# A change to a kernel

A Trainium2 kernel in raw Bass. Each change is traced through the code before it is run; then its result is given, and at the end why.

## The inputs

From the reference program:

~~~python
D_MODEL = 1024
BATCH = 1
SEQ = 512
DEPTH = 2
GRID_W = 64
CTX_LEN = 256
HEAD_DIM = 64
ATTN_DIM = D_MODEL // 2
N_Q_HEADS = ATTN_DIM // HEAD_DIM
N_KV_HEADS = N_Q_HEADS // 4
Q_PER_KV = N_Q_HEADS // N_KV_HEADS
KV_DIM = N_KV_HEADS * HEAD_DIM
GMLP_DIM = D_MODEL - ATTN_DIM
GMLP_GROUP_DIM = 128
N_GMLP_GROUPS = GMLP_DIM // GMLP_GROUP_DIM
CHUNK = 128
MIX_DIM = ATTN_DIM + GMLP_DIM
IN_DIM = ATTN_DIM + 2 * KV_DIM + 2 * GMLP_DIM
FF_DIM = 4 * D_MODEL
Q_BLOCK = 128
ROPE_THETA = 10000.0
EPS = 1e-6
N_MOD = 6
D_MIX = 1024
MLA_HEADS = 6
MLA_Q_RANK = 256
MLA_KV_RANK = 128
MLA_NOPE = 64
MLA_ROPE = 32
MLA_V = 64
POOL_WINDOWS = (2, 4, 8, 16)
POOL_GROUP = 64
POOL_WIDTH = POOL_GROUP * len(POOL_WINDOWS)
FOX_HEADS = 6
FOX_HEAD_DIM = 64
FOX_GATE_BIAS_INIT = 2.0
BLOCK_Q = 128
D_FF = 2816
IN_Q_A = MLA_Q_RANK
IN_KV_A = MLA_KV_RANK
IN_K_ROPE = MLA_ROPE
IN_POOL = POOL_WIDTH
IN_FOX_QKV = 3 * FOX_HEADS * FOX_HEAD_DIM
IN_FOX_F = FOX_HEADS
_drawn_inputs = setup_inputs
def setup_inputs(seed=0):
    out = dict(first_inputs(seed))
    for name, value in second_inputs(seed + 1).items():
        if name != "x":
            out[name + "_2"] = value
    return out
def setup_inputs(seed=0):
    import zlib
    import numpy as np
    out = dict(_drawn_inputs(seed))
    spreads = {}
    factors = {'ctx': 3.222,
     'norm1_g': 4.04,
     'q_norm_g': 8.0,
     'k_norm_g': 8.0,
     'gmlp_norm_g': 6.942,
     'b_spatial': 7.113,
     'norm2_g': 2.79,
     'ffn1_norm_2': 8.0,
     'mix_norm_2': 7.382,
     'q_a_norm_2': 8.0,
     'kv_a_norm_2': 21.626,
     'pool_scale_2': 8.0,
     'ffn2_norm_2': 8.0,
     'final_norm_2': 7.877}
    for name, (base, spread) in spreads.items():
        noise = np.random.default_rng([zlib.crc32(name.encode()), seed]).standard_normal(out[name].shape)
        drawn = base * np.exp(spread * noise) if base else spread * noise
        out[name] = __import__('jax').numpy.asarray(drawn.astype(out[name].dtype))
    for name, factor in factors.items():
        out[name] = (out[name] * factor).astype(out[name].dtype)
    return out
~~~

## The kernel

This version passes the check below. Parts that the changes do not touch are left out, as marked.

~~~python
import math
import numpy as np
import concourse.bass as bass
from concourse import mybir
F32 = mybir.dt.float32
F32R = mybir.dt.float32r
ALU = mybir.AluOpType
ACT = mybir.ActivationFunctionType
AX = mybir.AxisListType
P = 128
D = 1024
KD = D // P
T = 512
C = 256
TT = T // P
CT = C // P
EPS = 1e-6
L = 2
# ... lines 19 to 79 left out
def build_program(nc, a, out):
    from contextlib import ExitStack
    ctx = ExitStack()
    with ctx:
        slab = ctx.enter_context(nc.sbuf_tensor("slab", [P, 53120], F32))
        at = [nc.sbuf_base - 53120 * 4]
# ... lines 86 to 150 left out
        ps = ctx.enter_context(nc.psum_tensor("ps", [P, 8 * BANK], F32))
        ident = konst[:, K_IDENT:K_IDENT + P]
        def bank(b, n=BANK):
            return ps[:, b * BANK:b * BANK + n]
# ... lines 155 to 163 left out
        W = {"lat": T, "ctx": C}
        names = ("w_hi w_lo chunk_done z_taken gate_taken up_taken silu_ready relu_ready t_ready mid_hi mid_lo r_taken "
                 "sq_done sq_part sq_last rs_col rs_diag rs_cast sumsq sum_ready root_ready rstd_ready norm_t h_hi h_lo "
                 "warm_zero mod_used mod_taken mod_turned mod_added fd_free macc msum madd ws_turned ws_copied g_turned g_var g_root g_rs g_hat g_mixed gm_s gm_t gm_hi gm_lo "
                 "k_ms k_root k_rs k_n q_ms q_sum q_root q_rs q_rot q_fin k_his k_los q_his q_los v_turned v_copied "
# ... lines 169 to 173 left out
        dma_names = ("w_loaded0 w_loaded1 mod_loaded0 mod_loaded1 mod_loaded2 mod_loaded3 fd_loaded0 fd_loaded1 fd_loaded2 "
                     "ctx_loaded konst_loaded rows_loaded "
                     "x_loaded rope_loaded ws_loaded rf_loaded mla_loaded bd_loaded stored").split()
        S = {n: ctx.enter_context(nc.semaphore(n)) for n in names + dma_names}
# ... lines 178 to 182 left out
        for n in ("z_taken", "r_taken", "t_ready", "relu_ready", "mid_lo"):
# ... lines 184 to 196 left out
            def at(self, name, k):
                return self.base[name] + k
# ... lines 199 to 201 left out
            counts = dict(rs_col=1, rs_diag=sum(W[s] // P for s in sets), rs_cast=len(sets)) if compact else dict(rstd_ready=n)
            Stage("norm", dict(counts, sum_ready=1, root_ready=n, norm_t=KD * len(sets), h_hi=KD * len(sets),
                               h_lo=KD * len(sets)), sets=sets, a_col=a_col, b_col=b_col, to_h=to_h, block2=block2, compact=compact)
        def col(r):
            return lambda s, m: pc[:, r + m:r + m + 1]
        def no_shift(s, m):
            return zero_col[:, 0:1]
        Stage("setup", {})
        Stage("mod", {})
        for l in range(L):
            both = ("lat", "ctx")
            more = both if l < L - 1 else ("lat",)
            def a_col(i, l=l):
                return lambda s, m: gains[:, l, i, 0 if s == "lat" else 1, m:m + 1]
            def b_col(i, l=l):
                return lambda s, m: modv[:, l, 24 * i + m, (0 if s == "lat" else 1):(1 if s == "lat" else 2)]
            def gate(i, l=l):
# ... lines 219 to 225 stand in the diff
            for s in more[::-1]:
                nq = W[s] // P
                keys = C + T if s == "lat" else C
                U = 8 * nq
                groups = U * (2 if keys > BANK else 1)
                n_prep = 6 if s == "lat" else 8
                Stage("attention", dict(s_ready=U, s_max=U, p_exp=U, p_inv=U, p_norm=U, p_turned=groups, q_his=n_prep, q_los=n_prep,
                                        pt_act=groups // 2, pt_dve=groups // 2, pv_done=U // 2,
                                        ao_hi=4, ao_lo=4, gm_hi=4 * len(more) * (s == "lat"), gm_lo=4 * len(more) * (s == "lat")),
                      first=True, s=s, l=l, nq=nq, heads=8, qk=heads_qk, ahead=ahead, leads=s != "lat", last_keys=s == more[-1],
                      gm=[(s2, g) for s2 in more for g in range(4)] if s == "lat" else [])
                ahead = stages[-1]
            Stage("linear_r", dict(r_taken=8, sumsq=1, sq_part=1, sq_last=len(more)), 8, src="w_out", l=l, sets=more, gate=gate(0), group=None,
                  final=True, kt=KD, prep=None, block2=False)
            add_norm(more, a_col(1), b_col(1))
            for g in range(FF1_GROUPS):
                Stage("linear_sqrelu", dict(relu_ready=8, t_ready=8, mid_hi=8, mid_lo=8), 8, l=l, sets=more, group=g)
                last = g == FF1_GROUPS - 1
                ends = last and l == L - 1
                split_sq = len(more) * (last and not ends)
                Stage("linear_r", dict(r_taken=8, sumsq=1 * last, norm_t=8 * ends, h_hi=8 * ends, h_lo=8 * ends,
                                       sq_part=int(split_sq > 0), sq_last=split_sq), 8,
                      src="w_ff2", l=l, sets=more, gate=gate(1), group=g, final=last, kt=KD,
                      prep=(R_F1, hh_lat, hl_lat) if ends else None, block2=ends)
        lat = ("lat",)
        for l in range(L):
# ... lines 252 to 255 left out
            for part in ("ffn1", "mix", "ffn2"):
                if part == "mix":
                    Stage("linear_z2", dict(z_taken=16, sum_ready=1, root_ready=1, rstd_ready=1), 16, l=l, sets=lat)
# ... lines 259 to 264 left out
                    U = 12 * TT
                    Stage("attention", dict(s_ready=U, s_max=U, p_exp=U, p_inv=U, p_norm=U, p_turned=U, q_his=20, q_los=20, sel_done=6, o_zero=4, c_rows=4, c_lo=4, pt_act=U,
                                            pv_done=U // 2, ao_hi=6, ao_lo=6),
                          first=False, s="lat", l=l, nq=TT, heads=12, mixer=mixer, z2=z2, ahead=None, leads=False)
# ... lines 269 to 288 left out
        Stage("finish", dict(sum_ready=1, root_ready=1, rs_col=1, y_turned=1, y_copied=TT, y_scaled=TT))
# ... lines 290 to 317 left out
        for st in stages:
# ... lines 319 to 327 left out
        def feeds(st):
            return id(st) in feed_ends
# ... lines 330 to 362 left out
        k_rs = {"lat": scr[:, 5888:6400], "ctx": scr[:, 6400:6656]}
        def squares(t, s):
            if t == 2:
                return zt(4, s)
            if t == 3:
                return scr[:, 7424:7936] if s == "lat" else zt(5, s)
            if s == "lat":
                return scr[:, 9472:9984] if t == 1 else scr[:, 8960:9472]
            return scr[:, 256:512] if t == 1 else scr[:, 0:256]
        def z1_taken(t):
            return Z1_TILES.index(t) + 1
        def among_units(st, u):
            if not (st.first and st.last_keys):
                return None
            return ({1: "sums", 2: "biases", 3: "k0", 4: "hi", 5: "k1", 6: "rotate", 7: "turn", 8: "lo"} if st.l == 0 else
                    {1: "turn", 4: "k0", 6: "k1", 7: "hi", 9: "lo"}).get(u)
        def g_bank(g, s):
# ... lines 380 to 388 stand in the diff
        def q_scale(st, u):
            hd, qt = unit(st, u)
            t = qt + (TT if st.s == "ctx" else 0)
            return rq[:, t, hd:hd + 1]
        k_all = scr[:, 5120:5888]
        v_all = scr[:, 6656:7424].rearrange("p (t f) -> p t f", t=6)
        wq_b = scr[:, 0:1536].rearrange("p (k h m) -> p k h m", k=2, h=MLA_H)
        wkv_b = scr[:, 11392:12160].rearrange("p (a h f) -> p a h f", a=2, h=MLA_H)
        mla_kt = [scr[:, 1920 + 512 * i:2432 + 512 * i] for i in range(6)]
        mla_qt = [scr[:, 4992 + 512 * i:5504 + 512 * i] for i in range(6)]
        mla_sq = [scr[:, 8064 + 512 * i:8576 + 512 * i] for i in range(3)]
        mla_rs = [scr[:, 9600 + 512 * i:10112 + 512 * i] for i in range(2)]
        mla_tb = z[:, 10240:10752]
        pool_bd = scr[:, 11136:11392].rearrange("p (j m) -> p j m", j=2)
        ctx_hi, ctx_lo = ctx_scr[:, 0:2048], ctx_scr[:, 2048:4096]
        pool_a = ctx_lo[:, 0:1024].rearrange("p (j t) -> p j t", j=2)
        pool_b = ctx_lo[:, 1024:2048].rearrange("p (j t) -> p j t", j=2)
# ... lines 406 to 413 left out
        def att_pt(st, u, c0, c1):
            p0 = (8960 + 768 * (u % 4)) if st.first else 9088 + 512 * (u % 4)
            return scr[:, p0 + c0:p0 + c1]
# ... lines 417 to 465 left out
            return found
        def on_act(st, i):
            return i % 2 == 0 if st.first else True
        def copies(st, i, act):
            return sum(on_act(st, j) == act for j in range(i))
        def units_of(st):
            return st.heads * st.nq
        def steps(st, more):
            return range(units_of(st) + (0 if st.leads else more))
        def older(st, u, back):
            if u >= back:
                return (st, u - back) if u - back < units_of(st) else (None, 0)
            before = st.ahead
            if before and u - back + units_of(before) >= 0:
                return before, u - back + units_of(before)
            return None, 0
        def lag(st):
# ... lines 483 to 494 stand in the diff
            if r not in at:
                return None
            hd = 2 * pair + 2 + at.index(r)
            if st.first:
                if hd < st.heads:
                    return st.s, hd
                return ("lat", hd - st.heads) if st.s == "ctx" else None
            return hd if hd < st.heads else None
        def low_behind(st):
            return 2 if st.nq > 2 else 1
        def q_rows(s, hd):
            r = 64 * (hd % 2)
            q = q_hl[hd % 4]
            return zt(hd // 2, s)[r:r + 64, :], q[r:r + 64, 0:W[s]], q[64 - r:128 - r, 0:W[s]]
        def scr_tile(a0):
            return scr_r[:, a0:a0 + T]
        def split2(hd):
# ... lines 512 to 541 left out
        S_WIDE = 32
# ... lines 543 to 547 left out
        def next_split(u):
            if u < 0:
                return None
            c = 16 if u == S_WIDE - 1 else chunk_ends(u) and chunk_ends(u) + 1
# ... lines 552 to 577 left out
        with nc.Block() as block:
            @block.sync
            def _(sp):
# ... lines 581 to 613 left out
                for st in stages:
                    if st.kind == "setup":
# ... lines 616 to 619 left out
                        for t in range(TT):
                            sp.dma_start(z[:, t * D:(t + 1) * D], a["x"][0, t * P:(t + 1) * P, :]).then_inc(S["x_loaded"], 16)
                        mod_load(0)
                        for t in range(CT):
                            sp.dma_start(z[:, (TT + t) * D:(TT + t + 1) * D], a["ctx"][0, t * P:(t + 1) * P, :]
# ... lines 625 to 632 left out
                    elif st.kind == "linear_z":
# ... lines 634 to 637 left out
                        for c in range(2 if st.l == 0 else 0, st.chunks):
                            load_chunk(st, c, c % 2, KD, w[:, :, Z1_TILES[c] * P:(Z1_TILES[c] + 1) * P])
                            if c == 3:
                                if st.chunk0:
                                    sp.wait_ge(S["chunk_done"], st.chunk0)
                                sp.dma_start(ws_raw[:, :, :], a["w_spatial"][st.l].rearrange("g p q -> p g q")
                                             ).then_inc(S["ws_loaded"], 16)
                                for g in range(4):
                                    sp.dma_start(ws_bias[:, g, :], a["b_spatial"][st.l, g:g + 1, :].to_broadcast([P, P])
                                                 ).then_inc(S["ws_loaded"], 16)
                            if feeds(st):
                                load_pieces(st, c - 2)
                    elif st.kind == "linear_z2":
# ... lines 651 to 654 left out
                        for c in range(16):
# ... lines 656 to 679 left out
                            else:
                                t = Z2_TILES[c]
                                c0 = 128 * t if t < 3 else 416 + 128 * (t - 3)
                                load_chunk(st, c, c % 2, KD, w[:, :, c0:c0 + P])
                    elif st.kind == "linear_r":
# ... lines 685 to 687 left out
                        if feeds(st):
# ... lines 689 to 691 left out
                    elif st.kind == "linear_sqrelu":
                        w = rows_of(a["w_ff1"][st.l], 0, KD)
                        if feeds(st):
# ... lines 695 to 703 left out
                    elif st.kind == "finish":
                        for t in range(TT):
# ... lines 706 to 709 left out
                        sp.wait_ge(S["stored"], 16 * TT)
            @block.tensor
            def _(pe):
# ... lines 713 to 804 left out
                def column_sums(n, b):
                    pe.wait_ge(S["macc"], n + 1)
                    l, blk = feed_blocks[n]
                    for m in range(4):
                        for c in range(conds_of(l, blk)):
                            mm = nc.tensor.matmul(bank(b)[:, 2 * m + c:2 * m + c + 1], feed_acc(n, c)[:, m * P:(m + 1) * P],
                                                  one_col[:], start=True, stop=True)
                    mm.then_inc(S["msum"], 1)
# ... lines 813 to 821 left out
                def sums_of(st, banks, name):
                    if feeds(st):
                        pe.wait_ge(S[name], st.at(name, 7))
                        for n, b in zip(feed_ends[id(st)], banks):
                            if turned_sums(n):
                                turn_sums(st, n, name)
                            else:
                                column_sums(n, b)
# ... lines 830 to 836 left out
                def beside_units(st, u):
                    z2, mx = st.z2, st.mixer
                    c, part = chunk_of(u), u % PART
                    if c < len(Z2_TILES):
                        if part == 0:
                            pe.wait_ge(S["w_lo"], z2.chunk0 + c + 1)
                            pe.wait_ge(S["z_taken"], z2.at("z_taken", max(c, Z2_AHEAD - 1) if c > Z2_AHEAD else Z2_AHEAD - 1))
# ... lines 844 to 847 left out
                    if u == 1:
                        pe.wait_ge(S["z_taken"], z2.at("z_taken", Z2_AHEAD))
# ... lines 850 to 869 left out
                    if u in (19, 22, 25):
# ... lines 871 to 875 left out
                        for t in range(TT):
                            mm = nc.tensor.transpose(bank(1)[:, t * P:(t + 1) * P], zt(11 + j)[:, t * P:(t + 1) * P], ident)
                        mm.then_inc(S["fox_vt"], 1)
                    if u == S_WIDE - 2:
# ... lines 880 to 883 left out
                def rotate(i):
                    nc.tensor.matmul(bank(7), konst[:, K_ROT64:K_ROT64 + P], zt(i), start=True, stop=True
                                     ).then_inc(S["q_rot"], 1)
# ... lines 887 to 898 left out
                for st in stages:
                    if st.kind == "setup":
# ... lines 901 to 904 left out
                        def turn_x(i0, i1):
                            for i in range(i0, i1):
# ... lines 907 to 913 left out
                        pe.wait_ge(S["x_loaded"], 16 * TT)
                        turn_x(0, 2 * TT)
# ... lines 916 to 919 left out
                    elif st.kind == "mod":
# ... lines 921 to 938 left out
                        turn_x(2 * TT, 2 * (TT + CT))
                        block(1)
                        pe.wait_ge(S["x_copied"], 2 * (TT + CT))
# ... lines 942 to 954 left out
                    elif st.kind == "norm":
# ... lines 956 to 962 left out
                        if not feeds(linear[[x.chunk0 for x in linear].index(st.chunk0) - 1]):
# ... lines 964 to 977 left out
                    elif st.kind == "linear_z":
                        def free(c, s):
                            pe.wait_ge(S["z_taken"], c + (st.at("z_taken", 0) + s - 1))
                        def chunk(c, name):
                            hi, lo = h[name]
                            def before(k):
                                n = KD * (name == "ctx") + k + 1
                                pe.wait_ge(S["h_lo"], st.at("h_lo", n - 2 * KD))
                            return products(bank(up_banks[name] + c % 2, W[name]), c % 2, KD, hi, lo, W[name],
                                            before if c == 0 else None)
                        def g_turn(j):
                            for i, s, t in g_tiles(j, st.more):
                                mm = nc.tensor.transpose(g_bank(i, s)[:, t * P:(t + 1) * P], zt(10 + i, s)[:, t * P:(t + 1) * P], ident)
                            mm.then_inc(S["g_turned"], 1)
                        def g_mix(j):
                            pe.wait_ge(S["g_hat"], st.at("g_hat", j + 1))
                            for i, s, t in g_tiles(j, st.more):
# ... lines 995 to 1005 stand in the diff
                        for c in range(2):
                            pe.wait_ge(S["w_lo"], st.chunk0 + c + 1)
                            free(c, 0)
                        product_pair([bank(c, T) for c in range(2)], KD, hh_lat, hl_lat, T,
                                     lambda k: pe.wait_ge(S["h_lo"], st.at("h_lo", k + 1 - 2 * KD)))
                        for c, name in [(0, "ctx"), (1, "ctx")] + [(c, s) for c in range(2, 14) for s in st.more]:
                            if name == "lat":
                                pe.wait_ge(S["w_lo"], st.chunk0 + c + 1)
                                free(c, 0)
                            mm = chunk(c, name)
                            if name != (st.sets if c < 2 else st.more)[-1]:
                                continue
                            mm.then_inc(S["chunk_done"], 1)
                            if c == 2:
                                pe.wait_ge(S["z_taken"], st.at("z_taken", 2))
                                for s, b in (("lat", 2), ("ctx", 3)):
                                    mm = nc.tensor.matmul(bank(b, W[s]), konst[:, K_AVG64:K_AVG64 + P], squares(4, s),
                                                          start=True, stop=True)
                                mm.then_inc(S["k_ms"], 1)
                                for s, b in (("lat", 6), ("ctx", 7)):
                                    for t in range(W[s] // P):
                                        mm = nc.tensor.transpose(bank(b)[:, t * P:(t + 1) * P], zt(5, s)[:, t * P:(t + 1) * P], ident)
                                mm.then_inc(S["v_turned"], 1)
                            if c == 4:
                                pe.wait_ge(S["k_root"], st.at("k_root", 1))
                                pe.wait_ge(S["v_copied"], st.at("v_copied", 1))
                                pe.wait_ge(S["ws_loaded"], st.at("ws_loaded", 80))
                                for g in range(4):
                                    mm = nc.tensor.transpose(bank(2)[:, g * P:(g + 1) * P], ws_raw[:, g, :], ident)
                                mm.then_inc(S["ws_turned"], 1)
                                if feeds(st):
                                    column_sums(0, 7)
                            if c == 5:
                                pe.wait_ge(S["ws_copied"], st.at("ws_copied", 1))
                                g_turn(0)
                            if c == 6:
                                if feeds(st):
# ... lines 1043 to 1072 stand in the diff
                                pe.wait_ge(S["q_fin"], st.at("q_fin", 3))
                                rotate(2)
                        if not feeds(st):
                            pe.wait_ge(S["q_fin"], st.at("q_fin", 4))
                            rotate(3)
                    elif st.kind == "linear_z2":
                        mx = st.mixer
                        def h_ready(k):
                            pe.wait_ge(S["h_lo"], st.at("h_lo", k + 1 - KD))
                        for c in range(Z2_AHEAD):
                            pe.wait_ge(S["w_lo"], st.chunk0 + c + 1)
                            pe.wait_ge(S["z_taken"], st.at("z_taken", c - 1))
                            products(bank(c % 2), c % 2, KD, hh_lat, hl_lat, T, h_ready if c == 0 else None
                                     ).then_inc(S["chunk_done"], 1)
                            if c == 0:
                                norm_sum(st, {"lat": 4})
                            if c == 2:
# ... lines 1090 to 1129 left out
                    elif st.kind == "linear_r":
# ... lines 1131 to 1158 left out
                        elif tail(st):
                            run_linear(st, taken, down_banks, mid2, inputs="mid_lo", splits=[(0, 2, st.sets)])
                            for c in (2, 4, 6):
                                run_linear(st, taken, down_banks, mid2, splits=[(c, c + 2, st.sets)])
                                if c == 4:
                                    turn_y(st, range(4), range(TT))
# ... lines 1165 to 1171 left out
                        else:
                            run_linear(st, taken, down_banks, mid1 if st.src == "w_ff2" else mid2, inputs="mid_lo")
                        sums_of(st, (2, 6), "r_taken")
                    elif st.kind == "attention":
                        if st.first:
                            pe.wait_ge(S["z_taken"], st.at("z_taken", -1))
                            pe.wait_ge(S["gm_s"], st.at("gm_s", 0))
                            pe.wait_ge(S["v_copied"], st.at("v_copied", 0))
                        else:
                            pe.wait_ge(S["r_const"], 4)
                            pe.wait_ge(S["mla_vc"], st.mixer.at("mla_vc", 4))
                        U = st.heads * st.nq
                        def scores(u):
                            hd, qt = unit(st, u)
                            n = n_keys(st, qt)
                            if st.at("p_exp", u + 1 - s_depth(st, u)) > 0:
                                pe.wait_ge(S["p_exp"], st.at("p_exp", u + 1 - s_depth(st, u)))
# ... lines 1189 to 1195 stand in the diff
                                    pe.wait_ge(S["q_los"], st.at("q_los", hd - 1))
                                    pe.wait_ge(S["k_los"], st.qk.at("k_los", 2 + 2 * (hd // 4)))
                                q = q_hl[hd % 4][:, qt * P:(qt + 1) * P]
                                for c0 in range(0, n, BANK):
                                    c1 = min(n, c0 + BANK)
                                    nc.tensor.matmul(dst[:, c0:c1], q, k_hi[:, hd // 4, c0:c1], start=True, stop=False)
                                    mm = nc.tensor.matmul(dst[:, c0:c1], q, k_lo[hd // 4][:, c0:c1], start=False, stop=True)
                            else:
                                if qt == 0:
                                    pe.wait_ge(S["q_los"], st.at("q_los", 2 * hd - 2))
                                    if hd >= MLA_H:
                                        f = hd - MLA_H
                                        pe.wait_ge(S["sel_done"], st.at("sel_done", f + 1))
                                        if f < 4:
                                            pe.wait_ge(S["c_rows"], st.at("c_rows", f + 1))
                                            pe.wait_ge(S["c_lo"], st.at("c_lo", f + 1))
                                r1 = MLA_D if hd < MLA_H else P
# ... lines 1213 to 1234 left out
                        def values(st, v):
# ... lines 1236 to 1243 left out
                            if st.first and pair == 1 and qt == 0:
                                pe.wait_ge(S["q_fin"], st.qk.at("q_fin", 5))
# ... lines 1246 to 1253 left out
                            for kt in range(nk):
                                for r in range(2):
# ... lines 1256 to 1259 left out
                                    else:
                                        c0 = kt * P + 64 * r
                                        val = zt(11 + (hd - MLA_H) // 2)[:, c0:c0 + 64]
# ... lines 1263 to 1266 left out
                        for u in steps(st, lag(st) + 2):
                            if u < U:
                                scores(u)
                                if among_units(st, u) == "sums":
                                    pe.wait_ge(S["q_fin"], st.qk.at("q_fin", 4))
                                    column_sums(3, 7)
# ... lines 1273 to 1283 left out
                    elif st.kind == "finish":
                        pe.wait_ge(S["sumsq"], st.at("sumsq", 0))
                        for t in range(TT):
# ... lines 1287 to 1292 left out
            def _(act):
# ... lines 1294 to 1319 left out
                def prepare(qk, s, hd):
                    if s == "lat":
                        act.wait_ge(S["q_fin"], qk.at("q_fin", 2 + hd // 2))
                    else:
                        act.wait_ge(S["z_taken"], qk.at("z_taken", z1_taken(hd // 2)))
# ... lines 1325 to 1339 left out
                def beside_units(st, u):
# ... lines 1341 to 1356 left out
                    if u == S_WIDE:
# ... lines 1358 to 1363 left out
                def prepare2(st, hd):
# ... lines 1365 to 1373 left out
                    else:
                        act.wait_ge(S["z_taken"], st.z2.at("z_taken", 12 + 2 * ((hd - MLA_H) // 2) - 1))
# ... lines 1376 to 1387 left out
                for st in stages:
                    if st.kind == "setup":
# ... lines 1390 to 1413 left out
                        def take_x(i0, i1):
                            for i in range(i0, i1):
                                act.wait_ge(S["x_turned"], i + 1)
                                t, k0 = i // 2, 4 * (i % 2)
                                dst = x_lat[:, k0:k0 + 4, t * P:(t + 1) * P] if t < TT else \
                                    x_ctx[:, k0:k0 + 4, (t - TT) * P:(t - TT + 1) * P]
# ... lines 1420 to 1423 left out
                        take_x(0, 2 * TT)
# ... lines 1425 to 1441 left out
                        act.wait_ge(S["x_copied"], 2 * TT)
                        square_x("lat", 0)
                        take_x(2 * TT, 2 * (TT + CT))
                        act.wait_ge(S["x_copied"], 2 * (TT + CT))
# ... lines 1446 to 1463 left out
                    elif st.kind == "linear_z2":
                        deferred_root(st)
                        mx = st.mixer
                        for c in range(Z2_AHEAD):
                            if c == 1:
                                act.wait_ge(S["rf_loaded"], mx.at("rf_loaded", 48))
                            if 1 <= c <= 3:
                                act.wait_ge(S["z_taken"], st.at("z_taken", c))
# ... lines 1472 to 1494 left out
                    elif st.kind == "linear_z":
                        up_banks = {"lat": 0, "ctx": 4}
                        def hat(j):
                            act.wait_ge(S["g_rs"], st.at("g_rs", j + 1))
                            for n, (g, s, t) in enumerate(g_tiles(j, st.more)):
                                o = nc.scalar.activation(zt(10 + g, s)[:, t * P:(t + 1) * P], g_bank(g, s)[:, t * P:(t + 1) * P],
                                                         ACT.Identity, bias=gmu[:, n, :], scale=grs[:, n, :])
                            o.then_inc(S["g_hat"], 1)
                        def g_root(j):
                            n = len(g_tiles(j, st.more))
                            act.wait_ge(S["g_var"], st.at("g_var", j + 1))
                            nc.scalar.activation(grs[:, 0:n, :], grs[:, 0:n, :], ACT.Sqrt).then_inc(S["g_root"], 1)
                        for c in range(st.chunks):
                            if c < 13:
                                split(st.chunk0 + c + 2, c % 2, KD if c < 12 else next_kt(st))
                            if c == 3:
                                act.wait_ge(S["k_ms"], st.at("k_ms", 1))
                                root(k_rs["lat"], bank(2))
                                root(k_rs["ctx"], bank(3, C)).then_inc(S["k_root"], 1)
                                act.wait_ge(S["v_turned"], st.at("v_turned", 1))
                                nc.scalar.activation(v_all[:, 2:6, :].rearrange("p t f -> p (t f)"), bank(6), ACT.Copy)
                                nc.scalar.activation(v_all[:, 0:2, :].rearrange("p t f -> p (t f)"), bank(7, C), ACT.Copy
                                                     ).then_inc(S["v_copied"], 1)
# ... lines 1518 to 1524 stand in the diff
                            sets = st.sets if c < 2 else st.more
                            for name in sets:
                                b = bank(up_banks[name] + c % 2, W[name])
                                if t < 4:
                                    o = nc.scalar.activation(zt(t, name), b, ACT.Identity, scale=pc[:, R_QK + st.l:R_QK + st.l + 1])
                                else:
                                    o = nc.scalar.activation(zt(t, name), b, ACT.Gelu_apprx_tanh if t >= 6 else ACT.Copy)
                            if t <= 4:
                                if t == 2:
                                    act.wait_ge(S["q_fin"], st.at("q_fin", 1))
                                for name in sets:
                                    o = nc.scalar.activation(squares(t, name), bank(up_banks[name] + c % 2, W[name]), ACT.Square)
                            o.then_inc(S["z_taken"], 1)
                            if c == 4:
                                act.wait_ge(S["ws_turned"], st.at("ws_turned", 1))
                                nc.scalar.activation(ws_t.rearrange("p g q -> p (g q)"), bank(2), ACT.Copy
# ... lines 1541 to 1543 left out
                            if c in (8, 9):
                                kv = c - 8
                                act.wait_ge(S["q_fin"], st.at("q_fin", 1))
# ... lines 1547 to 1549 left out
                            if c == 12:
                                if feeds(st):
                                    act.wait_ge(S["fd_free"], 16)
                                for hd in range(2):
                                    prepare(st, "ctx" if "ctx" in st.more else "lat", hd)
# ... lines 1555 to 1613 left out
                    elif st.kind == "attention":
# ... lines 1615 to 1626 left out
                        for u in steps(st, lag(st) + 3):
# ... lines 1628 to 1645 left out
                            if st.first and u >= 3 and u % 2 and u // 2 <= len(st.gm):
                                s2, g = st.gm[u // 2 - 1]
                                act.wait_ge(S["gm_t"], st.qk.at("gm_t", g + 1))
# ... lines 1649 to 1658 left out
                        if not st.leads:
                            take_out(st, st.heads // 2 - 1)
                    elif st.kind == "finish":
                        use_table(ACT.Sqrt)
                        act.wait_ge(S["sum_ready"], st.at("sum_ready", 1))
                        root(rs_col[:, 0:TT], bank(y_bank(3, 1))[:, Y_SUMS:Y_SUMS + TT]).then_inc(S["root_ready"], 1)
                        act.wait_ge(S["rs_col"], st.at("rs_col", 1))
                        act.wait_ge(S["y_turned"], st.at("y_turned", 0))
                        for t in range(TT):
# ... lines 1668 to 1670 left out
            def _(dve):
# ... lines 1672 to 1763 left out
                def take_z2(z2, c):
                    dve.wait_ge(S["chunk_done"], z2.chunk0 + c + 1)
                    t = Z2_TILES[c]
                    if 5 <= t < 8:
                        nc.vector.scalar_tensor_tensor(zt(t), bank(c % 2 if c < Z2_AHEAD else 0), HD ** -0.5, rstd2, ALU.mult,
                                                       ALU.mult).then_inc(S["z_taken"], 1)
                    else:
                        nc.vector.tensor_tensor(zt(t), bank(c % 2 if c < Z2_AHEAD else 0), rstd2, ALU.mult
                                                ).then_inc(S["z_taken"], 1)
                def ahead_of_unit(st, u):
                    c = chunk_ends(u)
                    if c is not None:
                        take_z2(st.z2, c)
                        if c == len(Z2_TILES) - 1:
                            nc.vector.memset(marks[:, 0:1], 0.0).then_inc(S["z_taken"], 1)
                def beside_units(st, u):
# ... lines 1780 to 1794 left out
                    if u == S_WIDE + 2:
# ... lines 1796 to 1801 left out
                def turn(qk, i, n, dst):
                    dve.wait_ge(S["q_rot"], qk.at("q_rot", n + 1))
                    if n:
                        dve.wait_ge(S["q_fin"], qk.at("q_fin", n))
# ... lines 1806 to 1808 left out
                    nc.vector.tensor_tensor(dst, zt(i), tmp, ALU.add).then_inc(S["q_fin"], 1)
# ... lines 1810 to 1815 left out
                for st in stages:
# ... lines 1817 to 1901 left out
                    elif st.kind == "linear_z":
                        add_biases()
                        def g_stats(j, first, last):
                            tiles = g_tiles(j, st.more)
# ... lines 1906 to 1915 left out
                        def g_rstd(j):
                            n = len(g_tiles(j, st.more))
                            dve.wait_ge(S["g_root"], st.at("g_root", j + 1))
                            link(nc.vector.reciprocal(grs[:, 0:n, :], grs[:, 0:n, :]))
                            nc.vector.scalar_tensor_tensor(gmu[:, 0:n, :], mv[:, 0:n, 0:1], -1.0, grs[:, 0:n, :], ALU.mult, ALU.mult
                                                           ).then_inc(S["g_rs"], 1)
                        def scaled(j):
                            dve.wait_ge(S["g_mixed"], st.at("g_mixed", j + 1))
                            for g in (2 * j, 2 * j + 1):
                                for s in st.more:
                                    nt = W[s] // P
                                    o = nc.vector.scalar_tensor_tensor(
                                        zt(10 + g, s).rearrange("p (t c) -> p t c", t=nt),
                                        g_bank(g, s).rearrange("p (t c) -> p t c", t=nt),
                                        pc[:, R_GM + 4 * st.l + g:R_GM + 4 * st.l + g + 1],
                                        ws_bias[:, g:g + 1, :].to_broadcast([P, nt, P]), ALU.mult, ALU.add)
                            o.then_inc(S["gm_s"], 1)
                        def modulation_done(n, b):
# ... lines 1934 to 1939 stand in the diff
                            if c < 13:
                                split(st.chunk0 + c + 2, c % 2, KD if c < 12 else next_kt(st))
                            if c == 4:
                                dve.wait_ge(S["k_root"], st.at("k_root", 1))
                                nc.vector.reciprocal(k_rs["lat"], k_rs["lat"])
                                nc.vector.reciprocal(k_rs["ctx"], k_rs["ctx"]).then_inc(S["k_rs"], 1)
                                dve.wait_ge(S["k_rs"], st.at("k_rs", 1))
                                gk = pc[:, R_QK + 2 + st.l:R_QK + 3 + st.l]
                                nc.vector.scalar_tensor_tensor(zt(4), zt(4), gk, k_rs["lat"], ALU.mult, ALU.mult
                                                               ).then_inc(S["k_n"], 1)
                                nc.vector.scalar_tensor_tensor(k_part("ctx"), zt(4, "ctx"), gk, k_rs["ctx"], ALU.mult, ALU.mult
                                                               ).then_inc(S["k_n"], 1)
                                modulation_done(0, 7)
                            if c == 5:
                                dve.wait_ge(S["rope_loaded"], 16)
                                dve.wait_ge(S["g_turned"], st.at("g_turned", 1))
                                g_stats(0, 0, half)
                            if c == 6:
                                g_stats(0, half, 2 * half)
# ... lines 1959 to 1978 stand in the diff
                                dve.wait_ge(S["q_root"], st.at("q_root", 1))
                                x = q_scales(st.more, 0, 4)
                                nc.vector.reciprocal(x, x).then_inc(S["q_rs"], 1)
                            if c == 12:
                                scaled(1)
                                turn(st, 2, 3, zt(2))
                                for hd in range(2):
                                    prepare(st.at("q_his", hd + 1), "ctx" if "ctx" in st.more else "lat", hd)
                    elif st.kind == "linear_z2":
                        deferred_rstd(st)
                        mx = st.mixer
                        u2 = z[:, 3 * T:5 * T].rearrange("p (j t) -> p j t", j=2)
                        ft = zt(15)[0:FOX_H, :]
                        def normed(k, r, rs):
                            nc.vector.scalar_tensor_tensor(zt(k), zt(k), pc[:, r:r + 1], rs, ALU.mult, ALU.mult
                                                           ).then_inc(S["mla_n"], 1)
                        for c in range(Z2_AHEAD):
# ... lines 1996 to 2004 left out
                            if c == 7:
                                dve.wait_ge(S["z_taken"], st.at("z_taken", 4))
# ... lines 2007 to 2033 left out
                    elif st.kind == "linear_r":
                        add_biases()
                        def pair(c, nkt):
                            for s in range(2):
                                if feeds(st):
# ... lines 2039 to 2066 left out
                        if feeds(st):
# ... lines 2068 to 2072 left out
                    elif st.kind == "linear_sqrelu":
                        add_biases()
                        def pair(c, nkt):
                            for s in range(2):
                                if feeds(st):
# ... lines 2078 to 2090 left out
                        if feeds(st):
# ... lines 2092 to 2117 left out
                    elif st.kind == "attention":
# ... lines 2119 to 2131 left out
                        for u in steps(st, lag(st) + 3):
                            if not st.first:
                                ahead_of_unit(st, u)
                            if u < U:
# ... lines 2136 to 2139 left out
                                if st.first:
                                    if u == 0:
                                        dve.wait_ge(S["q_rs"], st.at("q_rs", 0))
# ... lines 2143 to 2179 left out
                        if not st.leads:
                            lower_out(st, st.heads // 2 - 1)
                    elif st.kind == "finish":
                        dve.wait_ge(S["root_ready"], st.at("root_ready", 1))
                        nc.vector.reciprocal(rs_col[:, 0:TT], rs_col[:, 0:TT]).then_inc(S["rs_col"], 1)
                        dve.wait_ge(S["rs_col"], st.at("rs_col", 1))
                        for t in range(TT):
                            dve.wait_ge(S["y_turned"], st.at("y_turned", int(t == TT - 1)))
# ... lines 2188 to 2190 left out
            def _(pool):
# ... lines 2192 to 2207 left out
                nc.gpsimd.memset(marks[:, 3:4], 0.0).then_inc(S["z_taken"], 2)
# ... lines 2209 to 2212 left out
                for st in stages:
# ... lines 2214 to 2224 left out
                    elif st.kind == "linear_z":
                        for g in range(4):
                            pool.wait_ge(S["gm_s"], st.at("gm_s", 1 + g // 2))
                            pool.wait_ge(S["z_taken"], st.at("z_taken", z1_taken(6 + g)))
                            for s in st.more:
                                o = nc.gpsimd.tensor_tensor(zt(6 + g, s), zt(10 + g, s), zt(6 + g, s), ALU.mult)
                            o.then_inc(S["gm_t"], 1)
# ... lines 2232 to 2249 left out
                    elif st.kind == "linear_z2":
# ... lines 2251 to 2256 left out
                        pool.wait_ge(S["z_taken"], st.at("z_taken", 6))
# ... lines 2258 to 2285 left out
~~~

## The check

Each version is built for the chip and then run in the instruction-level simulator with its race detector on. The run must end, and the outputs must be finite and agree with the reference within bounds. A version can fail by a data race, a semaphore race, a deadlock, NaN or inf, wrong values, a read of memory that it has not written, or a refusal by the build. The simulator fills memory that was never written with NaN and refuses most reads of bytes that still belong to an earlier tile.

## Change 1, to the kernel above

~~~diff
--- before.py
+++ after.py
@@ -219,7 +219,7 @@
                 return lambda s, m: modv[:, l, bass.ds(24 * i + 16 + m, 1), 0 if s == "lat" else 1]
             add_norm(both, a_col(0), b_col(0))
             Stage("linear_z", dict(z_taken=14, ws_turned=1, ws_copied=1, g_turned=2, g_var=2, g_root=2, g_rs=2, g_hat=2, g_mixed=2,
-                                   gm_s=2, gm_t=4, ws_loaded=80, k_ms=1, k_root=1, k_rs=1, k_n=2, q_ms=1, q_sum=1, q_root=1, q_rs=1, q_rot=5, q_fin=5,
+                                   gm_s=2, gm_t=4, ws_loaded=80, k_ms=1, k_root=1, k_rs=1, k_n=2, q_ms=3, q_sum=3, q_root=1, q_rs=1, q_rot=5, q_fin=5,
                                    k_his=4, k_los=4, q_his=2, q_los=2, v_turned=1, v_copied=1), 14, w="w_in", l=l, sets=both, more=more)
             heads_qk = stages[-1]
             ahead = None
@@ -380,9 +380,10 @@
             return bank((2, 6)[g % 2]) if s == "lat" else ps[:, 3 * BANK + C * (g % 2):3 * BANK + C * (g % 2) + C]
         def g_tiles(j, sets):
             return [(2 * j + i, s, t) for i in range(2) for s in sets for t in range(W[s] // P)]
+        Q_SUMS = 64
         def q_sums(b, sets, i0, i1):
             nt = TT + CT * ("ctx" in sets)
-            return bank(b)[:, 0:8 * nt].rearrange("p (t h) -> p t h", h=8)[:, :, 2 * i0:2 * i1]
+            return bank(b)[:, Q_SUMS:Q_SUMS + 8 * nt].rearrange("p (t h) -> p t h", h=8)[:, :, 2 * i0:2 * i1]
         def q_scales(sets, i0, i1):
             nt = TT + CT * ("ctx" in sets)
             return rq[:, 0:nt, 2 * i0:2 * i1]
@@ -483,12 +484,14 @@
             return 3 if st.first else 4
         def s_slot(st, u, n):
             if st.first:
-                b = 2 * ((u + 1) % 2)
+                b = (u + 2) % 4 if st.leads else 2 * ((u + 1) % 2)
             else:
                 b = 2 + u % 2 if u < S_WIDE else u % 4
             return ps[:, b * BANK:b * BANK + n]
         def s_depth(st, u):
-            return 2 if st.first or u < S_WIDE else 4
+            if st.first:
+                return 4 if st.leads else 2
+            return 2 if u < S_WIDE else 4
         def prepares(st, u):
             pair, r = divmod(u, 2 * st.nq)
             at = ((1, 3) if st.nq > 2 else (0, 2)) if st.first or pair > 1 else (3, 5)
@@ -995,11 +998,12 @@
                                 mm = nc.tensor.matmul(g_bank(i, s)[:, t * P:(t + 1) * P], zt(10 + i, s)[:, t * P:(t + 1) * P],
                                                       ws_t[:, i, :], start=True, stop=True)
                             mm.then_inc(S["g_mixed"], 1)
-                        def q_squares():
+                        def q_squares(i0, i1):
+                            pe.wait_ge(S["z_taken"], st.at("z_taken", z1_taken(i1 - 1)))
                             for s in st.more:
                                 for t in range(W[s] // P):
-                                    for i in range(4):
-                                        c0 = 8 * (t + TT * (s == "ctx")) + 2 * i
+                                    for i in range(i0, i1):
+                                        c0 = Q_SUMS + 8 * (t + TT * (s == "ctx")) + 2 * i
                                         mm = nc.tensor.matmul(bank(7)[:, c0:c0 + 2], squares(i, s)[:, t * P:(t + 1) * P],
                                                               konst[:, K_AVG64:K_AVG64 + P:HD], start=True, stop=True)
                             mm.then_inc(S["q_ms"], 1)
@@ -1043,30 +1047,31 @@
                                     pe.wait_ge(S["madd"], 2)
                                 pe.wait_ge(S["k_n"], st.at("k_n", 2))
                                 rotate(4)
-                            if c == 7 and feeds(st):
+                            if c == 7:
                                 pe.wait_ge(S["q_fin"], st.at("q_fin", 1))
-                                column_sums(1, 7)
+                                if feeds(st):
+                                    column_sums(1, 7)
+                                q_squares(0, 1)
                             if c == 8:
                                 g_mix(0)
                                 if feeds(st):
                                     pe.wait_ge(S["madd"], 3)
-                                pe.wait_ge(S["q_fin"], st.at("q_fin", 1))
-                                pe.wait_ge(S["z_taken"], st.at("z_taken", z1_taken(0)))
+                                pe.wait_ge(S["q_sum"], st.at("q_sum", 1))
                                 rotate(0)
                             if c == 9:
                                 pe.wait_ge(S["gm_s"], st.at("gm_s", 1))
                                 g_turn(1)
+                                pe.wait_ge(S["q_fin"], st.at("q_fin", 2))
                                 if feeds(st):
-                                    pe.wait_ge(S["q_fin"], st.at("q_fin", 2))
                                     column_sums(2, 7)
+                                q_squares(1, 2)
                             if c == 10:
                                 if feeds(st):
                                     pe.wait_ge(S["madd"], 4)
-                                pe.wait_ge(S["q_fin"], st.at("q_fin", 2))
-                                pe.wait_ge(S["z_taken"], st.at("z_taken", z1_taken(3)))
-                                q_squares()
+                                pe.wait_ge(S["q_sum"], st.at("q_sum", 2))
+                                q_squares(2, 4)
                             if c == 11:
-                                pe.wait_ge(S["q_sum"], st.at("q_sum", 1))
+                                pe.wait_ge(S["q_sum"], st.at("q_sum", 3))
                                 rotate(1)
                             if c == 12:
                                 g_mix(1)
@@ -1189,7 +1194,7 @@
                             if not st.first and u in (S_WIDE, S_WIDE + 1):
                                 pe.wait_ge(S["z_taken"], st.z2.at("z_taken", len(Z2_TILES)))
                             dst = s_slot(st, u, n)
-                            if st.first and u == 1:
+                            if st.first and u == (2 if st.leads else 1):
                                 pe.wait_ge(S["z_taken"], st.at("z_taken", 0))
                             if st.first:
                                 if qt == 0:
@@ -1518,7 +1523,7 @@
                             if c in (7, 11):
                                 g_root((c - 7) // 4)
                             if c == 11:
-                                act.wait_ge(S["q_sum"], st.at("q_sum", 1))
+                                act.wait_ge(S["q_sum"], st.at("q_sum", 3))
                                 root(q_scales(st.more, 0, 4), q_scales(st.more, 0, 4)).then_inc(S["q_root"], 1)
                             act.wait_ge(S["chunk_done"], st.chunk0 + c + 1)
                             t = Z1_TILES[c]
@@ -1934,6 +1939,9 @@
                             if feeds(st):
                                 due.append((feed_ends[id(st)][n], b))
                                 add_biases()
+                        def take_sums(n, i0, i1):
+                            dve.wait_ge(S["q_ms"], st.at("q_ms", n))
+                            nc.vector.tensor_copy(q_scales(st.more, i0, i1), q_sums(7, st.more, i0, i1)).then_inc(S["q_sum"], 1)
                         half = len(g_tiles(0, st.more)) // 2
                         for c in range(st.chunks):
                             add_pieces(st, c)
@@ -1959,20 +1967,21 @@
                                 turn(st, 4, 0, k_part("lat"))
                             if c == 7:
                                 g_rstd(0)
+                                take_sums(1, 0, 1)
                                 modulation_done(1, 7)
                             if c == 8:
                                 dve.wait_ge(S["ws_loaded"], st.at("ws_loaded", 80))
                                 scaled(0)
                                 turn(st, 0, 1, zt(0))
                             if c == 9:
+                                take_sums(2, 1, 2)
                                 modulation_done(2, 7)
                                 dve.wait_ge(S["g_turned"], st.at("g_turned", 2))
                                 g_stats(1, 0, half)
                                 lower_k(st, 0)
                             if c == 10:
                                 g_stats(1, half, 2 * half)
-                                dve.wait_ge(S["q_ms"], st.at("q_ms", 1))
-                                nc.vector.tensor_copy(q_scales(st.more, 0, 4), q_sums(7, st.more, 0, 4)).then_inc(S["q_sum"], 1)
+                                take_sums(3, 2, 4)
                             if c == 11:
                                 g_rstd(1)
                                 turn(st, 1, 2, zt(1))
~~~

### Trace

1. Hunks in order.
- Stage "linear_z": `q_ms` and `q_sum` counts go from 1 to 3.
- `Q_SUMS = 64`: the q sums move in their bank from column 0 to column 64.
- `s_slot`/`s_depth`: a `leads` attention stage rotates over banks 0 to 3 with depth 4, in place of banks 2 and 0 with depth 2.
- `q_squares(i0, i1)`: takes a range of tiles and waits for `z_taken` of tile `i1 - 1`.
- PE chunks 7 to 11: three square groups (tile 0, tile 1, tiles 2 and 3) in bank 7, with moved `q_fin`, `z_taken` and `q_sum` waits.
- `scores`: the last `z_taken` wait moves from u=1 to u=2 for a leading stage.
- ACT c=11: waits for `q_sum` 3.
- DVE: `take_sums` at c=7, 9 and 10 in place of one copy at c=10.

2. Counts. PE calls `q_squares` at c=7, 9 and 10, and each call ends in one `mm.then_inc(S["q_ms"], 1)`. DVE calls `take_sums` three times, and each increments `q_sum` once. Both calls stand outside the `feeds` condition, so both layers give 3. The stage declares 3 and 3, so layer 1's bases are right.

3. Columns. With both sets nt=6, so the sums occupy columns 64 to 111; with lat alone nt=4 and they occupy 64 to 95. Both fit in the 512 fp32 of a bank. `column_sums` writes `2 * m + c`, at most column 7. Does the start=True of a square matmul destroy the column sums waiting in bank 7? The Trainium skill's PSUM page says that this clears written bits over the bank, not data. Every matmul here is complete in itself (start and stop both True), so no later accumulation needs those bits.

4. Bank 7 at c=7. PE waits `q_fin` 1, so DVE's `turn(st, 4, 0, ...)` has read the rotation. PE then issues `column_sums(1, 7)` if feeding and `q_squares(0, 1)`. DVE waits `q_ms` 1 before reading the bank, and `modulation_done(1, 7)` follows. PE's next bank-7 write is `rotate(0)` at c=8, behind `madd` 3 when feeding and `q_sum` 1 always. Matmuls complete in program order, so `q_ms` 1 covers the column sums too. There is no PE/DVE overlap.

5. Bank 7 at c=8 to 11. The removed wait on `q_fin` 1 at c=8 now stands at c=7 on the same queue, and the removed `z1_taken(0)` wait is inside `q_squares(0, 1)`. At c=9 `q_fin` 2 is unconditional, so `turn(st, 0, 1, zt(0))` is finished with the bank. DVE reads after `q_ms` 2; PE's c=10 waits `madd` 4 and `q_sum` 2. At c=11 `rotate(1)` waits `q_sum` 3. Each overwrite has its reader behind it.

6. Does the layer-1 stage lose anything if it does not feed? There c=7 still waits `q_fin` 1, c=8 waits `q_sum` 1, c=9 waits `q_fin` 2 and c=10 waits `q_sum` 2. All four are outside the `feeds` condition.

7. Values. `take_sums` copies ranges 0:1, 1:2 and 2:4 into `rq` columns 0:2, 2:4 and 4:8, which together are the old 0:8. ACT's square root waits `q_sum` 3; DVE is FIFO and its increments fire at completion, so all three parts are present. Source and destination shapes match, and VectorE may read PSUM fp32 and write SBUF.

8. Can the c=7 wait on `z1_taken(0)` hang? `Z1_TILES` is left out. At c=7 chunk 7 has been issued, so `z_taken` can reach 8, which requires tile 0 at index 7 or lower. The old wait at c=8 alone would permit index 8. Other lines narrow this: `g_turn(1)` at c=9 needs tiles 12 and 13, covered by `free` only for indices 0 to 7. With 4, 5, 10 and 11 also early, two places remain there. Tile 3 is at index 10 or lower (the old c=10 wait), so 0 to 3 cannot all lie above 7. A natural order puts tile 0 at 7 or earlier, but the printed lines do not prove it. Tile 1 at c=9 needs index 9 or lower by the same reckoning.

9. Cycle around c=7, given tile 0 by index 7. PE waits for ACT's take of tile 0, at the latest its chunk-7 take. ACT's `g_root(0)` needs `g_var` from DVE, whose second half of `g_stats(0, ...)` is at c=6, ahead of the new wait. DVE's `g_rstd(0)` precedes `take_sums(1, 0, 1)`, so `g_rs` for `hat(0)` does not depend on it. Nothing printed makes ACT wait on DVE work after `take_sums`. At c=9, `q_fin` 2 comes from DVE's c=8, fed by PE's c=8. No cycle is visible.

10. Score slots of the leading (ctx) stage: n is at most 256, one bank. u=0, 1, 2, 3, 4 give banks 2, 3, 0, 1, 2. Is bank 3 free at u=1? It held the ctx gMLP products, and the stage opens with `gm_s` at 0, after `scaled(1)`. Bank 0 held chunk 12 and bank 1 chunk 13; the full `z_taken` wait at u=2 precedes both uses.

11. Reuse: u=4 waits `p_exp` 1, which is unit 0, the last user of bank 2. The last unit, u=15, uses bank 1 and waits 12, covering unit 11. For u below 3 the target is negative in layer 0, the only layer with a ctx stage, and no unit is overwritten.

12. Handover to lat. lat u=0 spans banks 2 and 3, last used by ctx units 12 and 13, and waits for 15 of 16. lat u=1 spans 0 and 1, last used by 14 and 15, and waits for all 16. The unchanged depth 2 covers this.

13. Does the delayed `z_taken` wait expose ctx bank 5, the target of chunk 13? At u=1 the extra PE work is `column_sums(3, 7)` in bank 7. The first turn trails by the lag of 3, so it comes after u=2.

14. Does depth 4 break a ring of probabilities or maxima? Those lines are left out. If PE turns unit u-3 after scoring u, then scores(u) stays behind the turn of u-4 in PE order; a four-slot ring of probabilities stays safe, while a shorter ring of maxima would not be shown safe.

15. Weighing. The riskiest new access is bank 7 shared by column sums and squares, closed by `pe.wait_ge(S["q_sum"], st.at("q_sum", 1))` and its later values. The new score banks are closed by the `p_exp` counts. What remains is the unseen chunk order (a hang) and unseen rings (a race); no printed line shows a fault, so a pass is expected.

Verdict before the run: it passes the check (chance of passing: 77 in 100).

### Result

The version passed the check.

## Why change 1 passed

A near version failed with a data race:

~~~text
PsumBankConflict: PSUM bank conflict (core 0): DVE READ(ps) and the earlier PE WRITE(ps) both use PSUM bank 7, partitions 0-31, and nothing orders them: the earlier instruction is PE instruction #555 and engine DVE is only synchronized with PE instructions through #549.
Prior Instruction I-2036 :  PE Matmult out=[dt.float32@ps_set+3688:[[4096, 128], [1, 2]]] in=[dt.float32@konst_78_set+512:[[1024, 128], [64, 2]], dt.float32@scr_62_set+128:[[12288, 128], [1, 128]]] start_tensor_calc=True stop_tensor_calc=True tile_size=(128, 128) tile_position=(0, 0)  update:S[q_ms]++1
[cut]
~~~

From that version to this one:

~~~diff
--- before.py
+++ after.py
@@ -1968,6 +1968,6 @@
                             if c == 7:
                                 g_rstd(0)
+                                take_sums(1, 0, 1)
                                 modulation_done(1, 7)
-                                take_sums(1, 0, 1)
                             if c == 8:
                                 dve.wait_ge(S["ws_loaded"], st.at("ws_loaded", 80))
@@ -1975,6 +1975,6 @@
                                 turn(st, 0, 1, zt(0))
                             if c == 9:
+                                take_sums(2, 1, 2)
                                 modulation_done(2, 7)
-                                take_sums(2, 1, 2)
                                 dve.wait_ge(S["g_turned"], st.at("g_turned", 2))
                                 g_stats(1, 0, half)
~~~

The easiest place to break is bank 7 at c=7 and c=9, where PE issues `column_sums` and then, with no wait for DVE's read between, `q_squares` into other columns of the same bank. `column_sums` signals `msum` before the squares are written. A DVE read released by `msum` alone can therefore meet the later PE writes. In this version `take_sums(1, 0, 1)` stands before `modulation_done(1, 7)`, and its `dve.wait_ge(S["q_ms"], st.at("q_ms", n))` holds the queue until the last square. TensorE matmuls complete in program order, so the column sums are finished too. `take_sums(2, 1, 2)` does the same at c=9.

The near version swaps both pairs. Its message names a PE write at offset 3688: 3688 − 7·512 = 104 = 64 + 8·5, so tile 0's square for the sixth token tile, the one that increments `q_ms`. DVE was synchronized only through #549. Six squares end at #555, so #549 is likely the last column sum, and the read is likely in `add_biases`, whose body is left out.

The deciding rule, from the PSUM page and the message, goes by bank and 32-partition quadrant, not by columns. By that page the near version could collide on a chip as well, if the read and the writes fall at the same time (not run).

The trace in hindsight. The forecast was right. Step 4 decided it: "DVE waits `q_ms` 1 before reading the bank, and `modulation_done(1, 7)` follows", with `q_ms` 1 covering the column sums. Step 15 named only the reverse side, the `q_sum` waits that protect DVE's reads from later PE writes; the near version broke the read side.

Step 9 is false in "Nothing printed makes ACT wait on DVE work after `take_sums`": at c=11 ACT waits `q_sum` 3, set by DVE at c=10. No cycle follows, since the wait that the change adds at PE's c=7 needs ACT only up to tile 0's take, by chunk 7.

Step 8 (chunk order) and step 14 (unseen rings) rested on left-out lines. The pass settles both for the simulator's run: no hang and no race there.

To carry over. When new matmuls are put into a PSUM bank and 32-partition quadrant right behind others whose result another engine reads, with no wait for that read between, check that this reader waits for the last of them, even if the columns differ. The order of two reads on the reader's queue can be what supplies that wait.
